# A change to a kernel

A Trainium2 kernel in Tile. Each change is traced through the code before it is run; then its result is given, and at the end why.

## The inputs

From the reference program:

~~~python
D_MODEL = 1024
BATCH = 1
SEQ = 256
DEPTH = 2
GRID_W = 64
CTX_LEN = 256
N_MIXERS = 2
N_A_LAYERS = (DEPTH + N_MIXERS - 1) // N_MIXERS
N_B_LAYERS = DEPTH // N_MIXERS
DN_ALPHA = (2.0 * DEPTH) ** 0.25
DN_BETA = (8.0 * DEPTH) ** -0.25
LN_EPS = 1e-5
CHUNK = 128
ROWS_PER_CHUNK = CHUNK // GRID_W
A_WIDTH = D_MODEL
A_HEADS = 8
A_GROUP = A_WIDTH // A_HEADS
GLA_HEADS = 4
GLA_DK = D_MODEL // 2 // GLA_HEADS
GLA_DV = D_MODEL // GLA_HEADS
GLA_QK = GLA_HEADS * GLA_DK
GLA_V = GLA_HEADS * GLA_DV
GLA_GATE_RANK = 16
GLA_TAU = 16.0
GLA_CHUNK = 64
GLA_IN = 2 * GLA_QK + 2 * GLA_V + 2 * GLA_GATE_RANK
PEER_HEADS = 8
PEER_NKEYS = 128
PEER_EXPERTS = PEER_NKEYS * PEER_NKEYS
PEER_QDIM = 128
PEER_HALF = PEER_QDIM // 2
PEER_TOPK = 16
PEER_BLOCK = 128
CHUNK_2 = 64
PE_DIM = 256
EPS = 1e-6
M_HEADS = 4
M_DK = 256
M_DV = 256
M_QK = M_HEADS * M_DK
M_V = M_HEADS * M_DV
CONV_K = 4
R_HEADS = 4
R_DK = 256
R_DV = 512
R_QK = R_HEADS * R_DK
R_V = R_HEADS * R_DV
def setup_inputs(seed=0):
    out = dict(first_inputs(seed))
    for name, value in second_inputs(seed + 1).items():
        if name != "x":
            out[name + "_2"] = value
    return out
def setup_inputs(seed=0):
    import zlib
    import numpy as np
    out = dict(_drawn_inputs(seed))
    spreads = {}
    factors = {'ctx': 3.191,
     'c_ctx': 4.461,
     'b_mod': 3.118,
     'a_norm_g': 8.0,
     'a_norm_b': 8.0,
     'a_b_s': 22.276,
     'b_w_gate': 2.992,
     'b_gate_bias': 8.0,
     'b_gn_g': 36.356,
     'conv_b_2': 8.0,
     'm_norm_g_2': 3.063,
     'r_norm_g_2': 2.778,
     'b_ff2_2': 3.299,
     'norm3_g_2': 14.737}
    for name, (base, spread) in spreads.items():
        noise = np.random.default_rng([zlib.crc32(name.encode()), seed]).standard_normal(out[name].shape)
        drawn = base * np.exp(spread * noise) if base else spread * noise
        out[name] = __import__('jax').numpy.asarray(drawn.astype(out[name].dtype))
    for name, factor in factors.items():
        out[name] = (out[name] * factor).astype(out[name].dtype)
    return out
~~~

## The kernel

This version passes the check below. Parts that the changes do not touch are left out, as marked.

~~~python
from contextlib import ExitStack
import numpy as np
import concourse.bass as bass
import concourse.tile as tile
import concourse.bacc as bacc
from concourse import mybir
from concourse.bass_utils import run_bass_kernel_spmd
F = mybir.dt.float32
R = mybir.dt.float32r
F16 = mybir.dt.float16
U32 = mybir.dt.uint32
U8 = mybir.dt.uint8
AF = mybir.ActivationFunctionType
OP = mybir.AluOpType
# ... lines 15 to 18 left out
RMS_EPS = 1e-6
# ... lines 20 to 23 left out
LOOK = 2
# ... lines 25 to 34 left out
NIL = Nil()
def drain(gen):
    for _ in gen:
        pass
def braid(main, n_main, side, n_side):
    done = 0.0
    for _ in main:
# ... lines 42 to 45 left out
    for _ in side:
        yield
class Body:
    def __init__(self, nc, tc, sb, ps, dram, order):
        self.nc, self.tc, self.sb, self.pp, self.dram = nc, tc, sb, ps, dram
        self.order = order
        self.dry = order is None
        self.asked = []
        self.cur = self.n_dma = self.n_split = self.live = self.ahead = 0
        self.raw, self.ready = {}, {}
        self.uid = 0
        self.mm, self.tr = nc.tensor.matmul, nc.tensor.transpose
        self.tick, self.due = 0, []
    def t(self, shape, dt=F, tag="", bufs=1):
        if self.dry:
            return NIL
        self.uid += 1
        return self.sb.tile(shape, dt, tag=tag, name=f"{tag}_{self.uid}", bufs=bufs)
    def p(self, shape, tag):
        if self.dry:
            return NIL
        self.uid += 1
        return self.pp.tile(shape, F, tag=tag, name=f"{tag}_{self.uid}", bufs={"acc": 4, "u": 2, "s": 2}[tag])
    def r4(self):
        return self.t([128, 1024], F, "r4", 3)
    def r2(self):
        return self.t([128, 512], F, "k2", 2)
    def r1(self):
        return self.t([128, 256], F, "k1", 6)
    def slot(self, shape, dt=F):
        return self.t(shape, dt, "H", 4)
    def act(self, out, in_, f=AF.Copy, **k):
        self.nc.scalar.activation(out, in_, f, **k)
    def row(self, name, off, n=1024, tile_=None):
        r = self.r4() if tile_ is None else tile_
        if not self.dry:
            a = self.dram[name]
            self.nc.sync.dma_start(r[:, :n], bass.AP(tensor=a.tensor, offset=a.offset + off, ap=[[0, 128], [1, n]]))
        return r
    def later(self, fn, n=1):
        if not self.dry:
            self.due.append((self.tick + n, fn))
    def settle(self, all_=True):
        while self.due and (all_ or any(t <= self.tick for t, _ in self.due)):
            now = [d for d in self.due if all_ or d[0] <= self.tick]
            self.due = [d for d in self.due if not (all_ or d[0] <= self.tick)]
            for _, fn in now:
                fn()
    def W(self, name, i, split=True):
        if self.dry:
            self.asked.append((name, i, split))
            return (NIL, NIL) if split else NIL
        assert self.order[self.cur] == (name, i, split)
        o = self.order
        while True:
            while self.n_dma < len(o) and self.live < 4:
                nm, j, _ = o[self.n_dma]
                raw = self.t([128, 1024], F, "raw", 4)
                self.nc.sync.dma_start(raw, self.dram[nm][j])
                self.raw[self.n_dma] = raw
                self.n_dma += 1
                self.live += 1
            if self.n_split < self.n_dma and self.ahead <= LOOK:
                raw = self.raw.pop(self.n_split)
                if not o[self.n_split][2]:
                    self.ready[self.n_split] = raw
                else:
                    h, l = self.t([128, 1024], R, "wh", 3), self.t([128, 1024], R, "wl", 3)
                    self.act(h, raw)
                    self.nc.vector.tensor_sub(l, raw, h.bitcast(F))
                    self.ready[self.n_split] = (h, l)
                    self.live -= 1
                    self.ahead += 1
                self.n_split += 1
                continue
            break
        if split:
            self.ahead -= 1
        else:
            self.live -= 1
        self.tick += 1
        self.settle(False)
        got = self.ready.pop(self.cur)
        self.cur += 1
        return got
    def mm_b(self, ps, w, x, n=128, cols=slice(None)):
        (wh, wl), (xh, xl) = w, x
        for k in range(8):
            a, b = wh[:, k * n:(k + 1) * n], wl[:, k * n:(k + 1) * n]
            self.mm(ps, a, xh[:, k, cols], start=k == 0, stop=False)
            self.mm(ps, a, xl[:, k, cols], start=False, stop=False)
            self.mm(ps, b, xh[:, k, cols], start=False, stop=k == 7)
    def mm_a(self, ps, w, xh, xl, start, stop):
        wh, wl = w
        for t in range(2):
            a, b = xh[:, t * 128:(t + 1) * 128], xl[:, t * 128:(t + 1) * 128]
            for d in range(2):
                self.mm(ps[t][d], a, wh[:, d * 512:(d + 1) * 512], start=start, stop=False)
            for d in range(2):
                self.mm(ps[t][d], a, wl[:, d * 512:(d + 1) * 512], start=False, stop=False)
            for d in range(2):
# ... lines 147 to 156 stand in the diff
        drain(self.gemm_a(*a, **k))
        return self.out
    def xt(self, src, dst, scale=None, shift=None, nk=8, off=0, tag="s"):
        v = self.nc.vector
        pend = None
        for j in range(nk // 2):
            ps = self.p([128, 2, 256], tag)
            for k in range(2):
                for t in range(2):
                    self.tr(ps[:, k, t * 128:(t + 1) * 128], src(t, 2 * j + k), self.ident)
            h, l = dst[0][:, 2 * j:2 * j + 2, off:off + 256], dst[1][:, 2 * j:2 * j + 2, off:off + 256]
            if scale is None:
                y = ps
            else:
                y = self.t([128, 2, 256], F, "k2", 2)
                for k in range(2):
                    s = scale(2 * j + k)
                    if shift is None:
                        v.tensor_scalar(y[:, k], ps[:, k], s, None, op0=OP.mult)
                    else:
                        v.tensor_scalar(y[:, k], ps[:, k], s, shift(2 * j + k), op0=OP.mult, op1=OP.add)
            self.act(h, y)
            if pend is not None:
                v.tensor_sub(*pend)
            pend = (l, y, h.bitcast(F))
            yield
        v.tensor_sub(*pend)
    def xt_tiles(self):
        return self.t([128, 8, 256], R, "xth"), self.t([128, 8, 256], R, "xtl")
    def rstd(self, out, var, eps, n=1):
        self.nc.vector.tensor_scalar(out, var, eps, None, op0=OP.add)
        self.nc.gpsimd.tensor_tensor(out, out, self.mhalf if n == 1 else self.mhalf4, op=OP.pow)
    def norm(self, x, n=1024):
        v = self.nc.vector
        nb = max(1, n // 512)
        st, mv = self.t([128, 2, 6], F, "st", 2), self.t([128, 2], F, "mv", 2)
# ... lines 193 to 210 left out
        self.col = self.t([128, self.n_col], F, "col")
# ... lines 212 to 216 left out
        self.xl, self.xc = self.t([128, 2, 1024], F, "xl"), self.t([128, 2, 1024], F, "xc")
        self.ident = self.cst[:, 0:128]
        self.upper = self.cst[:, 128:256]
# ... lines 220 to 231 left out
    def c(self, name, a=0, n=None):
        o, w = COLS[name]
        n = w - a if n is None else n
        return self.col[:, o + a:o + a + n]
    def mods(self, i, j, tag="s"):
        v = self.nc.vector
        ps = self.p([128, 256], tag)
        bias = self.k1()
# ... lines 240 to 246 left out
        row = self.k1()
# ... lines 248 to 252 left out
        tp = self.p([128, 2, 128], tag)
# ... lines 254 to 280 left out
    def mixer0(self):
# ... lines 282 to 285 left out
        xh, xl = self.slot([128, 8, 512], R), self.slot([128, 8, 512], R)
        drain(self.mods(0, 0))
        drain(self.mods(0, 1))
        for s in (0, 1):
            drain(self.xt(lambda t, k: X[s][:, t, k * 128:(k + 1) * 128], (xh, xl),
                          lambda k: self.mT[:, 0, 1, k, s:s + 1], lambda k: self.mT[:, 0, 0, k, s:s + 1], off=256 * s))
        V, U = self.slot([128, 4, 1024]), self.slot([128, 4, 1024])
        def group(name, g, x):
            ps = [self.p([128, 512], "acc") for _ in range(4)]
            for kp in range(4):
                wh, wl = self.W(name, g * 4 + kp)
                for k in range(2):
                    a, b = wh[:, k * 512:(k + 1) * 512], wl[:, k * 512:(k + 1) * 512]
                    for t in range(4):
                        c = slice(t * 128, (t + 1) * 128)
                        first, last = kp + k == 0, kp == 3 and k == 1
# ... lines 302 to 305 left out
        gr, br = self.row("a_g", 0), self.row("a_b", 0)
# ... lines 307 to 313 left out
        for t in range(4):
            mv, r = self.t([128, 2], F, "mv", 2), self.t([128, 1], F, "rs", 2)
# ... lines 316 to 320 left out
        drain(self.mods(0, 2))
# ... lines 322 to 333 left out
        for s in (0, 1):
            drain(self.xt(lambda t, k: U[:, 2 * s + t, k * 128:(k + 1) * 128], (uh, ul), off=256 * s, tag="u"))
        gs = [self.row_of(0, 2, s) for s in range(2)]
        for g in (0, 1):
# ... lines 338 to 345 left out
            if g == 0:
                drain(self.mods(0, 3))
                drain(self.mods(0, 4))
    def hat_xt(self, x, fold, space=None):
        if space is None:
            xt = self.xt_tiles()
        else:
            sp = self.slot([128, 2, 8, 256], R)
            xt = (sp[:, 0], sp[:, 1])
        yield from self.xt(lambda t, k: x[:, t, k * 128:(k + 1) * 128], xt, *fold)
        self.xt_out = xt
    def routing(self, li, x):
        v, nc, dry = self.nc.vector, self.nc, self.dry
        pk = {n: self.t([128, 256], F16, "pk" + n) for n in ("i1", "i2", "wh", "wl")}
        self.pk = pk
        v16 = self.t([128, 2, 8, 2, 16], F, "v16")
        iu = self.t([128, 2, 8, 2, 16], U32, "iu")
        tv = self.t([128, 2, 8, 16], F, "tv")
        tp = self.t([128, 2, 8, 16], U32, "tp")
        keys = self.t([128, 256], F, "keys")
# ... lines 366 to 424 left out
        vw = lambda a, pat, **k: a if dry else a.rearrange(pat, **k)
# ... lines 426 to 441 left out
        gf = self.t([128, 2, 256], F, "r4", 3)
# ... lines 443 to 458 left out
        I = []
# ... lines 460 to 489 left out
            v.tensor_sub(pk["wl"][:, c], ps[:, 2], pk["wh"][:, c])
# ... lines 491 to 493 left out
        for pr in range(n // 2):
# ... lines 495 to 503 left out
    def gate(self, piece, H):
# ... lines 505 to 520 left out
        def mult(t0, ps):
# ... lines 522 to 546 left out
        for i, _ in enumerate(main):
# ... lines 548 to 572 left out
    def peer(self, li, x, sides=None):
# ... lines 574 to 576 left out
        def with_side(gen, n, key):
            if key in sides:
                gen = braid(gen, n, *sides[key])
            drain(gen)
# ... lines 581 to 589 left out
        acc = self.accs()
# ... lines 591 to 596 left out
        g2 = self.gate(2, hs(2))
# ... lines 598 to 616 left out
    def gla_gates(self, x, wsp):
        nc, v = self.nc, self.nc.vector
        gw = self.k1()
# ... lines 620 to 623 left out
        ps = self.p([32, 256], "s")
        self.mm_b(ps, (gh, gl), x, n=32)
# ... lines 626 to 628 left out
        for d in range(2):
# ... lines 630 to 632 left out
            A, M = self.r4v(), self.r4v()
            for hp in range(2):
                ps = self.p([128, 2, 256], "s")
                for k in range(2):
                    h = 2 * hp + k
                    self.mm(ps[:, k], wg[:, h * 128:(h + 1) * 128], gT, start=True, stop=True)
                    bias = self.c("gbT", d * 4 + h, 1)
# ... lines 640 to 658 left out
    def k1(self):
        return self.t([128, 256], F, "k1", 6)
# ... lines 661 to 674 left out
    def gla_ctx(self, x):
        nc, v = self.nc, self.nc.vector
        A = self.slot([128, 5632])
# ... lines 678 to 680 left out
        self.S = self.t([128, 2, 4, 256], F, "xc")
# ... lines 682 to 688 left out
        ps = self.accs()
        gemm = self.gemm_a("bv", 0, x, ps=ps)
        for _ in range(3):
            next(gemm)
            yield
        for d in gates:
# ... lines 695 to 712 left out
            if d == 0:
                drain(gemm)
# ... lines 715 to 732 left out
    def gla_lat(self, x):
        nc, v = self.nc, self.nc.vector
        C = self.slot([128, 5632])
        view = lambda o, n, pat, **k: C[:, o:o + n] if self.dry else C[:, o:o + n].rearrange(pat, **k)
# ... lines 737 to 750 left out
        ps = self.accs()
# ... lines 752 to 802 left out
        drain(gv)
# ... lines 804 to 806 left out
        ps = self.run_a("br", 0, x)
# ... lines 808 to 813 left out
        cm = self.t([128, 2, 2, 128], U8, "k1", 6)
# ... lines 815 to 838 left out
        ps = self.accs()
        for h in range(4):
            a0, a1 = att(h, 0), att(h, 1)
            Q0, Q1 = K[0][1], K[1][1]
            for t in range(2):
# ... lines 844 to 852 left out
                for n, (l, j) in enumerate(todo):
                    self.mm(o, l, vh[j], start=False, stop=n == 2)
        for t in range(2):
            y = self.r4()
            self.head_norm([ps[t][h // 2][:, (h % 2) * 256:(h % 2 + 1) * 256] for h in range(4)], y, LN_EPS)
            v.tensor_mul(rr[:, t], rr[:, t], y)
        xt = self.xt_tiles()
        drain(self.xt(lambda t, k: rr[:, t, k * 128:(k + 1) * 128], xt))
        return self.run_a("bout", 0, xt)
    def head_norm(self, ps, out, eps, scale=None):
        v, n = self.nc.vector, len(ps)
        w = 1024 // n if n == 4 else 512
        st, mv = self.t([128, 4, 6], F, "hst", 2), self.t([128, 4, 2], F, "hmv", 2)
        for h in range(n):
            v.bn_stats(st[:, h], ps[h])
            v.bn_aggr(mv[:, h], st[:, h:h + 1])
        r, nb = self.t([128, 4], F, "hr", 2), self.t([128, 4], F, "hnb", 2)
        var = mv[:, :, 1]
        if scale is not None:
            v.tensor_mul(nb, var, scale)
            v.tensor_mul(nb, nb, scale)
            var = nb
        self.rstd(r, var, eps, 4)
        if scale is not None:
            v.tensor_mul(r, r, scale)
        v.scalar_tensor_tensor(nb, mv[:, :, 0], -1.0, r, op0=OP.mult, op1=OP.mult)
        w = None
        for h in range(n):
            o = out[h] if isinstance(out, list) else out[:, h * 256:(h + 1) * 256]
            if h % 2:
# ... lines 883 to 913 stand in the diff
            for k in range(8):
# ... lines 915 to 1033 stand in the diff
            for t in range(2):
# ... lines 1035 to 1090 stand in the diff
                v.tensor_mul(f, f, f)
                v.tensor_sub(l, f, h.bitcast(F))
                fq.append((h, l))
            if n >= 2:
# ... lines 1095 to 1118 stand in the diff
                o = x[:, t, c * 512:(c + 1) * 512]
                self.nc.vector.tensor_add(o, o, ps[t][c])
    def gated(self, ps, out, br, ng, f):
        v = self.nc.vector
        for t in range(2):
            for c in range(2):
                o = out[:, t, c * 512:(c + 1) * 512]
                v.tensor_add(o, ps[t][c], br[:, c * 512:(c + 1) * 512])
                self.act(o, o, f)
            if ng is not None:
                self.nc.gpsimd.tensor_tensor(out[:, t], out[:, t], ng, op=OP.mult)
    def scores(self, p, qk, h):
        for k in range(2):
            q, kk = qk[:, 2 * h + k, :], qk[:, 8 + 2 * h + k, :]
            self.mm(p[:, 0:256], kk[:, 0:128], q, start=k == 0, stop=k == 1)
        for k in range(2):
            q, kk = qk[:, 2 * h + k, :], qk[:, 8 + 2 * h + k, :]
            self.mm(p[:, 256:384], kk[:, 128:256], q[:, 128:256], start=k == 0, stop=k == 1)
N_IN = 12296
RV_OFF = 4096 + 8 + 2048
GM_OFF = RV_OFF + 4096
COLS = {}
def _cols(parts):
    o = 0
    out = []
    for n, a in parts:
        a = a.reshape(128, -1)
        COLS[n] = (o, a.shape[1])
        o += a.shape[1]
        out.append(a)
    return np.ascontiguousarray(np.concatenate(out, axis=1))
# ... lines 1150 to 1163 left out
def body(b, out):
# ... lines 1165 to 1173 left out
    drain(b.hat_xt(b.xc, b.fold(0, 3, 0, 1)))
# ... lines 1175 to 1182 left out
    acc = b.peer(0, b.xt_out, {"v0": (mods1((0, 5), (1, 0), (1, 1)), 30),
                               "v2": (braid(mods1((1, 2)), 10, late1(), 10), 10)})
    if STAGE == "cffn":
        for t in range(2):
            for d in range(2):
                b.act(b.xl[:, t, d * 512:(d + 1) * 512], acc[t][d])
        return dump(b.xl)
    def late2():
        yield from b.hat_xt(b.xc, b.fold(1, 0, 1, 1), True)
    sides = {"u0": (b.post(b.xc, acc, (0, 5, 1), None, 1), 30), "v0": (mods1((1, 3), (1, 4), (1, 5)), 30),
             "v2": (late2(), 8)}
    acc = b.peer(0, b.xt_out, sides)
    xc = b.xt_out
    ctx = b.gla_ctx(xc)
    post = b.post(b.xl, acc, (0, 5, 0), None, 0)
    drain(post)
    if STAGE == "xbhat":
        return dump(b.xl)
    drain(ctx)
    drain(b.hat_xt(b.xl, b.fold(1, 0, 1, 0)))
    b.affine(b.xl, 1, nc.gpsimd)
    ps = b.gla_lat(b.xt_out)
    drain(b.post(b.xl, ps, (1, 2, 0), None, 0))
    if STAGE == "xa1hat":
        return dump(b.xl)
    drain(b.hat_xt(b.xl, b.fold(1, 3, 2, 0)))
    b.affine(b.xl, 2, nc.gpsimd)
    acc = b.peer(1, b.xt_out)
    drain(b.post(b.xl, acc, (1, 5, 0), None, 0))
    b.affine(b.xl, 3, v)
    if STAGE == "xb1":
        return dump(b.xl)
    b.rot = b.t([128, 2048], F, "xc")
# ... lines 1216 to 1226 stand in the diff
    f32 = np.float32
    a["x"], a["ctx"] = _tiles(I["x"][0]), _tiles(I["ctx"][0])
    a["cT"] = np.ascontiguousarray(np.stack([_tcol(I["c"][0]), _tcol(I["c_ctx"])], axis=-1))
    bm = np.zeros((12, 4, 32, 256), f32)
    bm[:, :, 0] = bm[:, :, 1] = I["b_mod"].reshape(12, 4, 256)
    a["b_mod"] = bm.reshape(12, 128, 256)
    col = [("lngT", np.concatenate([_tcol(I["ln_g"][i, j]) for i in range(2) for j in range(2)], axis=1)),
           ("lnbT", np.concatenate([_tcol(I["ln_b"][i, j]) for i in range(2) for j in range(2)], axis=1)),
           ("bsT", I["a_b_s"][0].T),
# ... lines 1236 to 1243 stand in the diff
    for L in range(2):
        for j in range(2):
            bif[0:4, L * 2 + j] = b2[L, 4096 + 4 * j:4100 + 4 * j]
    col.append(("bif", bif))
    a["col"] = _cols(col)
    eye = np.eye(128, dtype=f32)
    r = np.arange(128)
    a["cst"] = np.ascontiguousarray(np.concatenate([
        eye, np.where(r[:, None] > r[None, :], f32(-1e30), f32(0)).astype(f32)], axis=1))
    a["iota"] = np.ascontiguousarray(np.broadcast_to(np.arange(128, dtype=f32), (128, 128)))
    for i in range(2):
        a[f"mod{i}"] = _kunits(I["w_mod"][i])
        a[f"wq{i}"] = _cunits(I["p_w_q"][i])
        a[f"u{i}"] = np.ascontiguousarray(I["p_u"][i].reshape(128, 128, 8, 128).transpose(1, 3, 2, 0)).reshape(128, 128, 1024)
        a[f"v{i}"] = np.ascontiguousarray(I["p_v"][i].reshape(128, 128, 1024).transpose(1, 0, 2))
    ky = np.zeros((2, 128, 256), f32)
    for i in range(2):
        for s in range(2):
            ky[i, s * 64:(s + 1) * 64, s * 128:(s + 1) * 128] = I["p_keys"][i, s].T
    a["keys"] = ky
    a["ain"], a["aout"] = _junits(I["a_w_in"][0]), _junits(I["a_w_out"][0])
    a["wsT"] = np.ascontiguousarray(I["a_w_s"][0].transpose(2, 0, 1))
    a["ln_g"], a["ln_b"] = I["ln_g"].reshape(-1), I["ln_b"].reshape(-1)
    a["a_g"], a["a_b"] = I["a_norm_g"].reshape(-1), I["a_norm_b"].reshape(-1)
    w = I["b_w_in"][0]
    a["bq"], a["bk"], a["bv"], a["br"] = _cunits(w[:, 0:512]), _cunits(w[:, 512:1024]), _kunits(w[:, 1024:2048]), _kunits(w[:, 2048:3072])
    a["bgl"] = np.ascontiguousarray(w[:, 3072:3104].reshape(8, 128, 32).transpose(1, 0, 2)).reshape(128, 256)
    wg = np.zeros((2, 32, 512), f32)
# ... lines 1272 to 1276 left out
    ns = np.zeros((128, 4, 128), f32)
    for h in range(4):
        ns[h, h] = -1.0
# ... lines 1280 to 1284 left out
    gam = [np.where(df >= 0, np.exp(np.maximum(df, 0) * lg[h]) / 16.0, 0.0) for h in range(4)]
# ... lines 1286 to 1288 left out
    for L in range(2):
# ... lines 1290 to 1304 left out
    dry = Body(NIL, NIL, NIL, NIL, NIL, None)
    dry.n_cst, dry.n_col = n_cst, n_col
    body(dry, NIL)
    nc = bacc.Bacc("TRN2", target_bir_lowering=False, num_devices=1)
    dram = {n: nc.dram_tensor(f"in_{n}", v.shape, F, kind="ExternalInput").ap() for n, v in a.items()}
    out = nc.dram_tensor("out", (128, 2, 1024), F, kind="ExternalOutput").ap()
    with tile.TileContext(nc) as tc, ExitStack() as st:
        sb = st.enter_context(tc.tile_pool(name="sb", bufs=1))
        ps = st.enter_context(tc.tile_pool(name="ps", bufs=1, space=bass.MemoryType.PSUM))
# ... lines 1314 to 1321 left out
~~~

## The check

Each version is built for the chip and then run in the instruction-level simulator with its race detector on. The run must end, and the outputs must be finite and agree with the reference within bounds. A version can fail by a data race, a semaphore race, a deadlock, NaN or inf, wrong values, a read of memory that it has not written, or a refusal by the build. The simulator fills memory that was never written with NaN and refuses most reads of bytes that still belong to an earlier tile. Tile gives a tile its slot at its first write; tiles of one tag take their slots in the order in which the code first writes them, while other ready work may be reordered; a deadlock over slots is found when the kernel is built.

## Change 1, to the kernel above

~~~diff
--- before.py
+++ after.py
@@ -147,10 +147,11 @@
                 self.mm(ps[t][d], b, wh[:, d * 512:(d + 1) * 512], start=False, stop=stop)
     def accs(self):
         return [[self.p([128, 512], "acc") for _ in range(2)] for _ in range(2)]
-    def gemm_a(self, name, first, x, kd=8, ps=None, split_x=None):
-        ps = self.accs() if ps is None else ps
+    def gemm_a(self, name, first, x, kd=8, ps=None):
         for k in range(kd):
-            self.mm_a(ps, self.W(name, first + k), x[0][:, k, :], x[1][:, k, :], k == 0, k == kd - 1)
+            w = self.W(name, first + k)
+            ps = self.accs() if ps is None else ps
+            self.mm_a(ps, w, x[0][:, k, :], x[1][:, k, :], k == 0, k == kd - 1)
             yield
         self.out = ps
     def run_a(self, *a, **k):
@@ -883,31 +884,48 @@
                 self.act(o, ps[h], AF.Identity, bias=nb[:, h:h + 1], scale=r[:, h:h + 1])
             else:
                 v.tensor_scalar(o, ps[h], mv[:, h, 0:1], r[:, h:h + 1], op0=OP.subtract, op1=OP.mult)
-    def rms(self, x):
-        xs = []
-        for t in range(2):
-            scr, y = self.r4(), self.r4()
-            ss = self.t([128, 1], F, "rs", 2)
-            self.act(scr, x[:, t], AF.Square, scale=1.0 / 32, accum_out=ss)
-            self.rstd(ss, ss, RMS_EPS)
-            self.nc.vector.tensor_scalar(y, x[:, t], ss, None, op0=OP.mult)
-            xs.append(y)
-        return xs
-    def rms_xt(self, x, name, L, xt):
-        xs = self.rms(x)
-        drain(self.xt(lambda t, k: xs[t][:, k * 128:(k + 1) * 128], xt, lambda k: self.c(name, L * 8 + k, 1)))
-        return xt
-    def block2(self, L, x):
+    def rms(self, x, g):
+        v, ys, ss = self.nc.vector, [], []
+        for t in range(2):
+            y, s = self.r4(), self.t([128, 1], F, "rs", 2)
+            self.act(y, x[:, t], AF.Square, scale=1.0 / 32, accum_out=s)
+            self.rstd(s, s, RMS_EPS)
+            ys.append(y)
+            ss.append(s)
+        for d in range(2):
+            c = slice(d * 512, (d + 1) * 512)
+            for t in range(2):
+                v.scalar_tensor_tensor(ys[t][:, c], x[:, t, c], ss[t], g[:, c], op0=OP.mult, op1=OP.mult)
+        return ys
+    def rms_xt(self, x, g, xt):
+        ys = self.rms(x, g)
+        return self.xt(lambda t, k: ys[t][:, k * 128:(k + 1) * 128], xt)
+    def fresh_a(self, name, first, xg, xt):
+        g = self.gemm_a(name, first, xt)
+        next(xg)
+        for _ in range(3):
+            next(xg)
+            next(g)
+            next(g)
+        drain(xg)
+        drain(g)
+        return self.out
+    def vw(self, a, pat, **k):
+        return a if self.dry else a.rearrange(pat, **k)
+    def steps(self, gen, n, gap=1):
+        def go():
+            if next(gen, self) is not self:
+                self.later(go, gap)
+        self.later(go, n)
+    def m_gates(self, L, xt):
         nc, v = self.nc, self.nc.vector
-        xt = self.rms_xt(x, "n1", L, self.xt_tiles())
-        def view(a_, o_, n_, pat_, **k):
-            return a_ if self.dry else a_[:, o_:o_ + n_].rearrange(pat_, **k)
         gw = self.k1()[:, 0:64]
         nc.sync.dma_start(gw, self.dram["gif"][L])
         gh, gl = self.t([128, 8, 8], R, "k1", 6), self.t([128, 8, 8], R, "k1", 6)
-        gf = gw if self.dry else gw.rearrange("p (k n) -> p k n", k=8)
+        gf = self.vw(gw, "p (k n) -> p k n", k=8)
         self.act(gh, gf)
         v.tensor_sub(gl, gf, gh.bitcast(F))
+        yield
         gp = self.p([4, 2, 256], "s")
         for s in range(2):
             c = slice(4 * s, 4 * s + 4)
@@ -915,119 +933,125 @@
                 self.mm(gp[:, s], gh[:, k, c], xt[0][:, k], start=k == 0, stop=False)
                 self.mm(gp[:, s], gh[:, k, c], xt[1][:, k], start=False, stop=False)
                 self.mm(gp[:, s], gl[:, k, c], xt[0][:, k], start=False, stop=k == 7)
-        ga, gb, gm_, gz, one = (self.k1()[0:4] for _ in range(5))
-        v.memset(one, 1.0)
+        yield
+        g2, g3 = self.t([4, 2, 256], F, "v16"), self.t([4, 2, 256], F, "iu")
+        ga, gz, gb, one = g2[:, 0], g2[:, 1], g3[:, 0], g3[:, 1]
         bi, bf = self.c("bif", L * 2, 1)[0:4], self.c("bif", L * 2 + 1, 1)[0:4]
+        nc.gpsimd.memset(one, 1.0)
         self.act(ga, gp[:, 1], AF.Abs, bias=bf)
         self.act(ga, ga, AF.Exp, scale=-1.0)
         self.act(ga, ga, AF.Ln, bias=1.0)
         v.tensor_scalar(gb, gp[:, 1], bf, 0.0, op0=OP.add, op1=OP.min)
+        yield
         v.tensor_sub(gb, gb, ga)
         v.tensor_tensor_scan(gz, one, gb, 0.0, op0=OP.mult, op1=OP.add)
         v.tensor_scalar(ga, gp[:, 0], bi, None, op0=OP.add)
         v.tensor_sub(ga, ga, gz)
-        v.tensor_tensor_scan(gm_, one, ga, 0.0, op0=OP.mult, op1=OP.max)
-        v.tensor_add(gz, gz, gm_)
+        v.tensor_tensor_scan(self.gm, one, ga, 0.0, op0=OP.mult, op1=OP.max)
+        v.tensor_add(gz, gz, self.gm)
+        yield
         tp = self.p([128, 2, 2, 4], "s")
         for j, a in enumerate((ga, gz)):
             for t in range(2):
                 self.tr(tp[:, j, t, :], a[:, t * 128:(t + 1) * 128], self.ident[0:4, 0:4])
-        aT, em = self.t([128, 2, 4], F, "aT"), self.t([128, 2, 4], F, "em")
-        v.tensor_copy(aT, tp[:, 0])
-        self.act(em, tp[:, 1], AF.Exp, scale=-1.0)
-        As = self.slot([128, 5632])
-        A, sT = view(As, 0, 4096, "p (n t) -> p n t", n=16), view(As, 4096, 1536, "p (h t) -> p h t", h=4)
-        for n in range(16):
-            ps = self.p([128, 256], "u")
-            self.mm_b(ps, self.W(f"cm{L}", n), xt)
-            cv, o = self.r2(), self.k1()
-            v.memset(cv[:, 0:3], 0.0)
+        v.tensor_copy(self.aT, tp[:, 0])
+        self.act(self.em, tp[:, 1], AF.Exp, scale=-1.0)
+        yield
+        for h in range(4):
+            p = self.p([128, 384], "s")
+            ns = self.rot[0:4, 1536 + h * 128:1536 + (h + 1) * 128]
+            self.mm(p[:, 0:256], ns, self.gm, start=True, stop=False)
+            self.mm(p[:, 0:128], self.ident, self.upper, start=False, stop=True)
+            self.mm(p[:, 256:384], ns, self.gm[:, 128:256], start=True, stop=False)
+            self.mm(p[:, 256:384], self.ident, self.upper, start=False, stop=True)
+            s = self.sT[:, h]
+            self.act(s[:, 0:256], p[:, 0:256], AF.Exp, bias=self.aT[:, 0, h:h + 1])
+            self.act(s[:, 256:384], p[:, 256:384], AF.Exp, bias=self.aT[:, 1, h:h + 1])
+            yield
+    def m_scores(self, A, h):
+        p = self.p([128, 384], "s")
+        self.scores(p, A, h)
+        s = self.sT[:, h]
+        self.later(lambda: self.nc.vector.scalar_tensor_tensor(s, p, 1.0 / 16, s, op0=OP.mult, op1=OP.mult))
+    def weighted(self, S, val, t):
+        ps = [self.p([128, val(0, 0).shape[-1]], g) for g in "uuss"]
+        for h in range(4):
+            if t == 0:
+                self.mm(ps[h], S[:, h, 0:128], val(0, h), start=True, stop=True)
+            else:
+                self.mm(ps[h], S[:, h, 128:256], val(0, h), start=True, stop=False)
+                self.mm(ps[h], S[:, h, 256:384], val(1, h), start=False, stop=True)
+        return ps
+    def m_out(self, mv, mo):
+        v = self.nc.vector
+        for t in range(2):
+            ps = self.weighted(self.sT, lambda j, h: mv[:, j, h, :], t)
+            yield
+            den = self.t([128, 4], F, "den", 2)
+            for h in range(4):
+                self.act(den[:, h:h + 1], ps[h][:, 256:257], AF.Abs)
+            v.tensor_tensor(den, den, self.em[:, t], op=OP.max)
+            v.reciprocal(den, den)
+            y = self.r4()
+            self.head_norm([p[:, 0:256] for p in ps], y, RMS_EPS, den)
+            yield
+            v.tensor_mul(mo[:, t], mo[:, t], y)
+            yield
+    def r_out(self, rv, rg):
+        v = self.nc.vector
+        for t in range(2):
+            ps = self.weighted(self.sR, lambda j, h: rv[:, j, h * 512:(h + 1) * 512], t)
+            yield
+            y1, y2 = self.r4(), self.r4()
+            self.head_norm(ps, [y1[:, 0:512], y1[:, 512:1024], y2[:, 0:512], y2[:, 512:1024]], RMS_EPS)
+            yield
+            v.tensor_mul(rg[:, t, 0:1024], rg[:, t, 0:1024], y1)
+            self.nc.gpsimd.tensor_tensor(rg[:, t, 1024:2048], rg[:, t, 1024:2048], y2, op=OP.mult)
+            yield
+    def block2(self, L, x):
+        nc, v = self.nc, self.nc.vector
+        vw = self.vw
+        xt = self.xt_tiles()
+        xg = self.rms_xt(x, self.row("n_g", (L * 3) * 1024), xt)
+        self.gm = self.t([4, 256], F, "keys")
+        self.aT, self.em = self.t([128, 2, 4], F, "aT"), self.t([128, 2, 4], F, "em")
+        As, B = self.slot([128, 5632]), self.slot([128, 4104])
+        A, self.sT = vw(As[:, 0:4096], "p (n t) -> p n t", n=16), vw(As[:, 4096:5632], "p (h t) -> p h t", h=4)
+        mv, mo = vw(B[:, 0:2056], "p (t h e) -> p t h e", t=2, h=4), vw(B[:, 2056:4104], "p (t e) -> p t e", t=2)
+        br = self.row("b_in", L * N_IN + 2048)
+        nc.gpsimd.memset(mv[:, :, :, 256:257], 1.0)
+        ps = self.fresh_a(f"kmv{L}", 0, xg, xt)
+        for t in range(2):
+            for c in range(2):
+                v.tensor_tensor(mv[:, t, 2 * c:2 * c + 2, 0:256], vw(ps[t][c], "p (h e) -> p h e", h=2),
+                                vw(br[:, c * 512:(c + 1) * 512], "p (h e) -> p h e", h=2), op=OP.add)
+        if not self.dry:
+            self.steps(self.m_gates(L, xt), 1)
+        def conv1(n, ps):
+            cv = self.r2()
+            nc.gpsimd.memset(cv[:, 0:3], 0.0)
             self.act(cv[:, 3:259], ps, AF.Identity, bias=self.c("bcm", L * 16 + n, 1))
+            self.later(lambda: conv2(n, cv))
+        def conv2(n, cv):
+            o = self.k1()
             w = lambda j: self.c("cw", (L * 4 + j) * 16 + n, 1)
             v.tensor_scalar(o, cv[:, 0:256], w(0), self.c("cb", L * 16 + n, 1), op0=OP.mult, op1=OP.add)
             for j in range(1, 4):
                 v.scalar_tensor_tensor(o, cv[:, j:j + 256], w(j), o, op0=OP.mult, op1=OP.add)
-            self.act(A[:, n, :], o, AF.Silu)
-        B = self.slot([128, 4104])
-        mv = view(B, 0, 2056, "p (t h e) -> p t h e", t=2, h=4)
-        mo = view(B, 2056, 2048, "p (t e) -> p t e", t=2)
-        v.memset(mv[:, :, :, 256:257], 1.0)
-        br = self.row("b_in", L * N_IN + 2048)
-        ps = self.run_a(f"kmv{L}", 0, xt)
-        for t in range(2):
-            for c in range(2):
-                o = mv[:, t, 2 * c:2 * c + 2, 0:256]
-                if not self.dry:
-                    v.tensor_tensor(o, ps[t][c].rearrange("p (h e) -> p h e", h=2),
-                                    br[:, c * 512:(c + 1) * 512].rearrange("p (h e) -> p h e", h=2), op=OP.add)
-        br = self.row("b_in", L * N_IN + 3072)
-        ng = self.row("mn_g", L * 1024)
+            self.later(lambda: self.act(A[:, n, :], o, AF.Silu))
+        for h in range(4):
+            for n in (2 * h, 2 * h + 1, 8 + 2 * h, 9 + 2 * h):
+                ps = self.p([128, 256], "u")
+                self.mm_b(ps, self.W(f"cm{L}", n), xt)
+                self.later(lambda n=n, ps=ps: conv1(n, ps))
+            self.later(lambda h=h: self.m_scores(A, h), 5)
+        br, ng = self.row("b_in", L * N_IN + 3072), self.row("mn_g", L * 1024)
         ps = self.run_a(f"kmo{L}", 0, xt)
         self.gated(ps, mo, br, ng, AF.Sigmoid)
-        nums = {}
-        DS = []
-        for h in range(4):
-            p = self.p([128, 384], "s")
-            ns = self.rot[0:4, 1536 + h * 128:1536 + (h + 1) * 128]
-            self.mm(p[:, 0:256], ns, gm_, start=True, stop=False)
-            self.mm(p[:, 0:128], self.ident, self.upper, start=False, stop=True)
-            self.mm(p[:, 256:384], ns, gm_[:, 128:256], start=True, stop=False)
-            self.mm(p[:, 256:384], self.ident, self.upper, start=False, stop=True)
-            Dm = self.t([128, 384], F, "k2", 2)
-            self.act(Dm[:, 0:256], p[:, 0:256], AF.Exp, bias=aT[:, 0, h:h + 1])
-            self.act(Dm[:, 256:384], p[:, 256:384], AF.Exp, bias=aT[:, 1, h:h + 1])
-            p = self.p([128, 384], "s")
-            self.scores(p, A, h)
-            s = sT[:, h]
-            v.scalar_tensor_tensor(s, p, 1.0 / 16, Dm, op0=OP.mult, op1=OP.mult)
-            DS.append(s)
-        for t in range(2):
-            ps = [self.p([128, 257], "acc") for _ in range(4)]
-            for h in range(4):
-                if t == 0:
-                    self.mm(ps[h], DS[h][:, 0:128], mv[:, 0, h, :], start=True, stop=True)
-                else:
-                    self.mm(ps[h], DS[h][:, 128:256], mv[:, 0, h, :], start=True, stop=False)
-                    self.mm(ps[h], DS[h][:, 256:384], mv[:, 1, h, :], start=False, stop=True)
-            den = self.t([128, 4], F, "den", 2)
-            for h in range(4):
-                self.act(den[:, h:h + 1], ps[h][:, 256:257], AF.Abs)
-            v.tensor_tensor(den, den, em[:, t], op=OP.max)
-            v.reciprocal(den, den)
-            y = self.r4()
-            self.head_norm([p[:, 0:256] for p in ps], y, RMS_EPS, den)
-            v.tensor_mul(mo[:, t], mo[:, t], y)
-        Ds = self.slot([128, 5632])
-        Dq, sR = view(Ds, 0, 4096, "p (n t) -> p n t", n=16), view(Ds, 4096, 1536, "p (h t) -> p h t", h=4)
-        cos, sin = self.rot[:, 1024:1280], self.rot[:, 1280:1536]
-        for n in range(8):
-            p1, p2 = self.p([128, 256], "u"), self.p([128, 256], "u")
-            self.mm_b(p1, self.W(f"cr{L}", 2 * n), xt)
-            self.mm_b(p2, self.W(f"cr{L}", 2 * n + 1), xt)
-            b1, b2 = (self.c("bcr", L * 16 + 2 * n + j, 1) for j in range(2))
-            o1, o2 = Dq[:, 2 * n, :], Dq[:, 2 * n + 1, :]
-            t1, t2 = self.k1(), self.k1()
-            v.scalar_tensor_tensor(t1, p1, b1, cos, op0=OP.add, op1=OP.mult)
-            v.scalar_tensor_tensor(t2, p2, b2, sin, op0=OP.add, op1=OP.mult)
-            v.tensor_sub(o1, t1, t2)
-            t1, t2 = self.k1(), self.k1()
-            v.scalar_tensor_tensor(t1, p1, b1, sin, op0=OP.add, op1=OP.mult)
-            v.scalar_tensor_tensor(t2, p2, b2, cos, op0=OP.add, op1=OP.mult)
-            v.tensor_add(o2, t1, t2)
-        Ym = self.slot([128, 2, 8, 256], R)
-        ym = (Ym[:, 0], Ym[:, 1])
-        drain(self.xt(lambda t, k: mo[:, t, k * 128:(k + 1) * 128], ym))
-        RS = []
-        for h in range(4):
-            p = self.p([128, 384], "s")
-            self.scores(p, Dq, h)
-            s = sR[:, h]
-            gam = self.rot[:, h * 256:(h + 1) * 256]
-            v.tensor_mul(s[:, 0:256], p[:, 0:256], gam)
-            v.tensor_mul(s[:, 256:384], p[:, 256:384], gam[:, 0:128])
-            RS.append(s)
+        if not self.dry:
+            self.steps(self.m_out(mv, mo), 1)
         rv = self.slot([128, 2, 2048])
-        rg = self.slot([128, 2, 2048])
+        Ym = None
         for g in range(2):
             br = self.row("b_in", L * N_IN + RV_OFF + g * 1024)
             ps = self.run_a(f"krv{L}", g * 8, xt)
@@ -1035,56 +1059,93 @@
                 for c in range(2):
                     o = slice(g * 1024 + c * 512, g * 1024 + (c + 1) * 512)
                     v.tensor_add(rv[:, t, o], ps[t][c], br[:, c * 512:(c + 1) * 512])
+            if g == 0:
+                Ds = self.slot([128, 5632])
+                Ym = self.slot([128, 2, 8, 256], R)
+                if not self.dry:
+                    self.steps(self.xt(lambda t, k: mo[:, t, k * 128:(k + 1) * 128], (Ym[:, 0], Ym[:, 1])), 1)
+        ym = (Ym[:, 0], Ym[:, 1])
+        Dq, self.sR = vw(Ds[:, 0:4096], "p (n t) -> p n t", n=16), vw(Ds[:, 4096:5632], "p (h t) -> p h t", h=4)
+        cos, sin = self.rot[:, 1024:1280], self.rot[:, 1280:1536]
+        def rope(n, p):
+            b1, b2 = (self.c("bcr", L * 16 + 2 * n + j, 1) for j in range(2))
+            for o, op, f1, f2 in ((Dq[:, 2 * n, :], OP.subtract, cos, sin), (Dq[:, 2 * n + 1, :], OP.add, sin, cos)):
+                t1, t2 = self.k1(), self.k1()
+                v.scalar_tensor_tensor(t1, p[:, 0], b1, f1, op0=OP.add, op1=OP.mult)
+                v.scalar_tensor_tensor(t2, p[:, 1], b2, f2, op0=OP.add, op1=OP.mult)
+                v.tensor_tensor(o, t1, t2, op=op)
+        def r_scores(h):
+            p = self.p([128, 384], "s")
+            self.scores(p, Dq, h)
+            def decay():
+                s, gam = self.sR[:, h], self.rot[:, h * 256:(h + 1) * 256]
+                v.tensor_mul(s[:, 0:256], p[:, 0:256], gam)
+                v.tensor_mul(s[:, 256:384], p[:, 256:384], gam[:, 0:128])
+            self.later(decay)
+        for h in range(4):
+            for n in (h, 4 + h):
+                p = self.p([128, 2, 256], "u")
+                for j in range(2):
+                    self.mm_b(p[:, j], self.W(f"cr{L}", 2 * n + j), xt)
+                self.later(lambda n=n, p=p: rope(n, p))
+            self.later(lambda h=h: r_scores(h), 3)
+        rg = self.slot([128, 2, 2048])
         for g in range(2):
-            br = self.row("b_in", L * N_IN + RV_OFF + 2048 + g * 1024)
-            ng = self.row("rn_g", L * 2048 + g * 1024)
+            br, ng = self.row("b_in", L * N_IN + RV_OFF + 2048 + g * 1024), self.row("rn_g", L * 2048 + g * 1024)
             ps = self.run_a(f"krg{L}", g * 8, xt)
             self.gated(ps, rg[:, :, g * 1024:(g + 1) * 1024], br, ng, AF.Silu)
-        for t in range(2):
-            ps = [self.p([128, 512], "acc") for _ in range(4)]
-            for h in range(4):
-                e = slice(h * 512, (h + 1) * 512)
-                if t == 0:
-                    self.mm(ps[h], RS[h][:, 0:128], rv[:, 0, e], start=True, stop=True)
-                else:
-                    self.mm(ps[h], RS[h][:, 128:256], rv[:, 0, e], start=True, stop=False)
-                    self.mm(ps[h], RS[h][:, 256:384], rv[:, 1, e], start=False, stop=True)
-            y1, y2 = self.r4(), self.r4()
-            self.head_norm(ps, [y1[:, 0:512], y1[:, 512:1024], y2[:, 0:512], y2[:, 512:1024]], RMS_EPS)
-            v.tensor_mul(rg[:, t, 0:1024], rg[:, t, 0:1024], y1)
-            nc.gpsimd.tensor_tensor(rg[:, t, 1024:2048], rg[:, t, 1024:2048], y2, op=OP.mult)
+        if not self.dry:
+            self.steps(self.r_out(rv, rg), 1)
+        br = self.row("b_in", L * N_IN + GM_OFF)
+        ps = self.run_a(f"kgm{L}", 0, xt)
+        self.settle()
         G = self.slot([128, 2, 2, 1024])
-        for j, nm in enumerate(("kgm", "kgr")):
-            br = self.row("b_in", L * N_IN + GM_OFF + j * 1024)
-            ps = self.run_a(f"{nm}{L}", 0, xt)
-            self.gated(ps, G[:, j], br, None, AF.Sigmoid)
+        self.gated(ps, G[:, 0], br, None, AF.Sigmoid)
         ps = self.run_a(f"kbm{L}", 0, ym)
         for t in range(2):
             for c in range(2):
                 o = G[:, 0, t, c * 512:(c + 1) * 512]
                 v.tensor_mul(o, o, ps[t][c])
         yh, yl = self.slot([128, 16, 256], R), self.slot([128, 16, 256], R)
-        drain(self.xt(lambda t, k: rg[:, t, k * 128:(k + 1) * 128], (yh, yl), nk=16))
+        if not self.dry:
+            self.steps(self.xt(lambda t, k: rg[:, t, k * 128:(k + 1) * 128], (yh, yl), nk=16), 1)
+        br = self.row("b_in", L * N_IN + GM_OFF + 1024)
+        ps = self.run_a(f"kgr{L}", 0, xt)
+        self.gated(ps, G[:, 1], br, None, AF.Sigmoid)
         ps = self.run_a(f"kbr{L}", 0, (yh, yl), kd=16)
-        for t in range(2):
-            for c in range(2):
+        for c in range(2):
+            for t in range(2):
                 o = G[:, 1, t, c * 512:(c + 1) * 512]
                 v.tensor_mul(o, o, ps[t][c])
                 v.tensor_add(o, o, G[:, 0, t, c * 512:(c + 1) * 512])
+        self.settle()
+        pp = self.pos_gemm(L)
         xm = self.xt_tiles()
-        drain(self.xt(lambda t, k: G[:, 1, t, k * 128:(k + 1) * 128], xm))
-        ps = self.run_a(f"kout{L}", 0, xm)
+        ps = self.fresh_a(f"kout{L}", 0, self.xt(lambda t, k: G[:, 1, t, k * 128:(k + 1) * 128], xm), xm)
         self.add_to(x, ps)
-        xt = self.rms_xt(x, "n2", L, self.xt_tiles())
+        xt = self.xt_tiles()
+        xg = self.rms_xt(x, self.row("n_g", (L * 3 + 1) * 1024), xt)
+        acc, fq, pre = self.accs(), [], []
+        next(xg)
+        pre = [(self.p([128, 256], "u"), self.W(f"cff{L}", n)) for n in range(2)]
+        for j in range(4):
+            next(xg, None)
+            for ps, (wh, wl) in pre:
+                for k in (2 * j, 2 * j + 1):
+                    a, b = wh[:, k * 128:(k + 1) * 128], wl[:, k * 128:(k + 1) * 128]
+                    self.mm(ps, a, xt[0][:, k], start=k == 0, stop=False)
+                    self.mm(ps, a, xt[1][:, k], start=False, stop=False)
+                    self.mm(ps, b, xt[0][:, k], start=False, stop=k == 7)
         br = self.row("b_ff2", L * 1024)
         for t in range(2):
             nc.gpsimd.tensor_tensor(x[:, t], x[:, t], br, op=OP.add)
-        acc = self.accs()
-        fq = []
         for n in range(34):
             if n < 32:
-                ps = self.p([128, 256], "u")
-                self.mm_b(ps, self.W(f"cff{L}", n), xt)
+                if n < 2:
+                    ps = pre[n][0]
+                else:
+                    ps = self.p([128, 256], "u")
+                    self.mm_b(ps, self.W(f"cff{L}", n), xt)
                 f, h, l = self.k1(), self.t([128, 256], R, "ah", 3), self.t([128, 256], R, "al", 3)
                 self.act(f, ps, AF.Relu, bias=self.c("bff", L * 32 + n, 1))
                 self.act(h, f, AF.Square)
@@ -1095,24 +1156,29 @@
                 h, l = fq.pop(0)
                 self.mm_a(acc, self.W(f"kff{L}", n - 2), h, l, n == 2, n == 33)
         self.add_to(x, acc)
-        pt = self.slot([128, 2, 2, 256], R)
-        pr = self.t([128, 2, 256], F, "k2", 2)
-        nc.sync.dma_start(pr, self.dram["pT"][L])
-        self.act(pt[:, 0], pr)
-        v.tensor_sub(pt[:, 1], pr, pt[:, 0].bitcast(F))
-        pp = self.slot([128, 2, 1024])
-        ps = self.run_a(f"kpe{L}", 0, (pt[:, 0], pt[:, 1]), kd=2)
-        for t in range(2):
-            for c in range(2):
-                self.act(pp[:, t, c * 512:(c + 1) * 512], ps[t][c])
-        xt = self.rms_xt(x, "n3", L, self.xt_tiles())
-        ps = self.run_a(f"kpg{L}", 0, xt)
+        xt = self.xt_tiles()
+        xg = self.rms_xt(x, self.row("n_g", (L * 3 + 2) * 1024), xt)
+        ps = self.fresh_a(f"kpg{L}", 0, xg, xt)
         for t in range(2):
             for c in range(2):
                 s, o = self.r2(), slice(c * 512, (c + 1) * 512)
                 self.act(s, ps[t][c], AF.Sigmoid)
                 v.tensor_mul(s, s, pp[:, t, o])
                 v.tensor_add(x[:, t, o], x[:, t, o], s)
+    def pos_gemm(self, L):
+        pr = self.t([128, 2, 256], F, "k2", 2)
+        self.nc.sync.dma_start(pr, self.dram["pT"][L])
+        ps = self.accs()
+        for k in range(2):
+            h, l = self.t([128, 256], R, "ah", 3), self.t([128, 256], R, "al", 3)
+            self.act(h, pr[:, k])
+            self.nc.vector.tensor_sub(l, pr[:, k], h.bitcast(F))
+            self.mm_a(ps, self.W(f"kpe{L}", k), h, l, k == 0, k == 1)
+        pp = self.slot([128, 2, 1024])
+        for t in range(2):
+            for c in range(2):
+                self.act(pp[:, t, c * 512:(c + 1) * 512], ps[t][c])
+        return pp
     def add_to(self, x, ps):
         for t in range(2):
             for c in range(2):
@@ -1216,11 +1282,9 @@
     nc.sync.dma_start(b.rot, b.dram["rot"])
     for L in range(2):
         b.block2(L, b.xl)
-    fg = b.row("final_g", 0)
-    xs = b.rms(b.xl)
+    ys = b.rms(b.xl, b.row("final_g", 0))
     for t in range(2):
-        v.tensor_mul(b.xl[:, t], xs[t], fg)
-        nc.sync.dma_start(out[:, t], b.xl[:, t])
+        nc.sync.dma_start(out[:, t], ys[t])
 def kernel(**I):
     I = {k: np.asarray(v) for k, v in I.items()}
     a = {}
@@ -1236,8 +1300,8 @@
            ("gbT", _tcol(I["b_gate_bias"][0].reshape(-1)))]
     b2 = I["b_in_2"]
     tc2 = lambda m: np.concatenate([_tcol(m[L]) for L in range(2)], axis=1)
-    col += [("n1", tc2(I["norm1_g_2"])), ("n2", tc2(I["norm2_g_2"])), ("n3", tc2(I["norm3_g_2"])),
-            ("bcm", tc2(b2[:, 0:2048])), ("bcr", tc2(b2[:, 4104:6152])), ("cb", tc2(I["conv_b_2"])),
+    a["n_g"] = np.stack([I[f"norm{j}_g_2"] for j in (1, 2, 3)], axis=1).reshape(-1)
+    col += [("bcm", tc2(b2[:, 0:2048])), ("bcr", tc2(b2[:, 4104:6152])), ("cb", tc2(I["conv_b_2"])),
             ("cw", np.concatenate([_tcol(I["conv_w_2"][L, j]) for L in range(2) for j in range(4)], axis=1)),
             ("bff", tc2(I["b_ff1_2"]))]
     bif = np.zeros((128, 4), f32)
~~~

### Trace

1. The diff, hunk by hunk.
- `gemm_a`: the "acc" PSUM tiles are requested after the first `W`; `split_x` goes.
- `rms`/`rms_xt`: the gain becomes a row in "r4" (3 slots). `fresh_a` and `steps` are new.
- `m_gates`, `m_scores`, `weighted`, `m_out`, `r_out`: deferred work on tags "s", "u", "v16", "iu", "keys", "k1", "r4".
- `block2`: new order over "H" (4 slots), plus deferred conv and rope.
- Tail: early `pos_gemm`, and two cff units fetched ahead (`pre`).
- `body` and host: output from `ys`, new `n_g`, columns n1 to n3 removed.

2. `gemm_a`. `w = self.W(name, first + k)` then `ps = self.accs() if ps is None else ps`. The second trip finds `ps` set, so all trips share one accumulator, and `start` is true at k=0 only. The printed caller with `ps=ps` keeps its tiles. Calls in left-out lines cannot be checked for `split_x`.

3. `rms`. Square with scale 1/32 accumulates sum(x²)/1024 into `s`, and y is scratch. Later `scalar_tensor_tensor(ys[t][:, c], x[:, t, c], ss[t], g[:, c], ...)` overwrites all 1024 columns in two halves. "r4" holds g, y0 and y1: three of three. The next row (`b_in`) takes g's slot, which frees after the four products and needs nothing from that row. "rs" holds two with bufs 2. `n_g` is stacked to (2,3,1024) and flattened, matching `(L * 3 + j) * 1024`.

4. `fresh_a`: does k read `xl` chunks not yet written? `xt` delays each low part by one yield. First `next(xg)`: high 0,1. Second: high 2,3 and low 0,1; then k=0,1 run. Fourth: low 4,5; then k=4,5. `drain(xg)` writes low 6,7 and `drain(g)` runs 6,7. Every chunk is written before it is read.

5. Dry and real weight order. `W` asserts its order. The `steps` generators are guarded by `not self.dry`, and `later` by its own test; none of the deferred functions calls `W`. The `pre` and `pos_gemm` calls run in both passes, so the lists agree.

6. `m_gates` starts one tick after kmv. Calls 1 to 5 give the split, matmuls, activations, scans and transposes; calls 6 to 9 write `sT` for h=0..3. For h=0 the fourth `cm` unit is tick 4, with conv1 at 5, conv2 at 6, Silu at 7, `m_scores` at 9 and the product at 10. `sT[:,0]` was written at tick 6. For h=3: last unit tick 16, scores 21, product 22, with `sT` from tick 9. kmo spans ticks 17 to 24, so all products precede `m_out`. The D matmuls and the two halves of `gp` share a bank, but each group ends before the next `start` there; the Trainium skill says `first_mm` clears bits and not data, so the finished half survives.

7. Small tiles. `g2` and `g3` are 2×256×4 = 2048 bytes per partition, exactly `v16` and `iu` at 2×8×2×16×4. `gm` is 1024 bytes, as `keys`. `one` is memset on GpSimd in SBUF before the scans. All scan operands start at partition 0, so there is no quadrant mismatch. GpSimd's new memsets touch only SBUF.

8. `m_out` and PSUM. `weighted` takes two "u" and two "s" tiles, each at most 512 fp32, one bank. It begins at tick 1 of krv0, after the last conv read "u". Six yields and an end use seven ticks out of krv0's eight. Its "r4" need is the krv row plus y per t: three. `r_out` in kgm uses the row plus y1 and y2: three; the t=1 pair waits on multiplications that need no new slot.

9. "H" by first write: B (memset), As, rv, Ym, Ds, rg, G, yh, yl, pp. Ds is requested before Ym but written later, at rope. B, As, rv and Ym fill four. Ds needs As, whose last reads are in `m_out`, emitted in krv0. rg needs B, whose last read is the Ym transpose: calls at ticks 1 to 5 of krv1. G needs rv or Ds; `r_out` ends at tick 7 of kgm and `self.settle()` precedes G. yh takes the other, and yl takes Ym, which frees after kbm, emitted before. pp takes rg after its transpose. No wait points forward.

10. Does kbr read yl too early? `nk=16` has eight yields, so nine calls; kgr gives eight ticks. Call 9, the last low pair, falls in the first `W` of kbr, where `settle(False)` precedes that unit's `mm_a`. The last pair is read at k=14,15, later still.

11. Rope and scores. For h the units n=h and 4+h fill indices 2h, 2h+1, 8+2h, 9+2h: exactly those `scores` reads. Rope runs one tick after the second unit, `r_scores` at three, decay at four. The signs match the removed form: p0·cos−p1·sin and p0·sin+p1·cos. The h=3 chain ends inside krg's 16 ticks. Lambdas bind `n=n, p=p, h=h`.

12. `pre`: a slot cycle on "wh"/"wl" (3 slots)? After `W` of kout 7, cff0 and cff1 are already split. `W(cff0)` splits cff2; `W(cff1)` emits a fourth split, which needs cff0's slot, while cff0's matmuls are emitted afterwards. Those matmuls need `xt` chunks and cff0's weights only. The transposes, high-part activations and subtractions for them take "s" PSUM and the single xth/xtl tiles, not wh, wl or raw. With other ready work free to pass the blocked split, they proceed, and the split follows. In strict program order on ScalarE it would stop, so this rests on that reordering.

13. The loop in `pre`: j=0 makes the second `next(xg, None)` call, giving low 0,1 before k=0,1; j=3 finishes the generator and low 6,7. The two "u" tiles are separate banks, so interleaved groups keep their bits. n=2 asks for a "u" tile after n=0's Relu is emitted.

14. xth/xtl with one slot: xm is written after kgr's matmuls on the old xt were emitted; the cff xt follows kout, and the kpg xt follows cff. `pos_gemm` uses two of three ah/al pairs, and pp stays in "H" until the end. `b_ff2` is added to x after the norm's reads are emitted, so Tile orders it.

15. Output: `ys[t]` is fully written by the products before the DMA. Columns shrink, and no printed line still reads n1, n2 or n3.

16. Forecast: no unwritten read, no forward slot wait on H, r4 or PSUM, and unchanged arithmetic. The riskiest access is the fourth "wh" write in `pre`, closed because cff0's `self.mm(ps, b, xt[0][:, k], ...)` depends on nothing behind that write. The version is expected to pass, with a build-time deadlock as the leading alternative.

Verdict before the run: it passes the check (chance of passing: 80 in 100).

### Result

The version deadlocked.

~~~text
DeadlockException: Deadlock detected!
Tile wh_6425_37647 (needed by I-37649, InstActivation from kernel.py::78) is waiting for a slot of tag 'wh' of pool 'sb' (bufs=3); all of that tag's slots are held by wh_6402_37571, wh_6405_37589, wh_6421_37640.
Tile raw_6427_37651 (needed by I-37652, InstDMACopy from kernel.py::104) is waiting for a slot of tag 'raw' of pool 'sb' (bufs=4); all of that tag's slots are held by raw_6401_37556, raw_6404_37575, raw_6407_37593, raw_6423_37644.
If the tiles on a line above must be live at the same time, raise bufs= for their tag or give some of them another tag.
  line 1375, in kernel: with tile.TileContext(nc) as tc, ExitStack() as st:
~~~

## Trying a fix

Step 12 names this cycle but wrongly trusts reordering. Three "wh" tiles are held: wh_6402, wh_6405 and wh_6421, which by the count of tiles are cff0, cff1 and cff2. The `pre` list calls `W` for cff1 before any cff0 matmul is emitted. That call finds `ahead` at 2 and splits cff3 into wh_6425, which needs cff0's slot. cff0's matmuls need later `xt` chunks, whose ScalarE writes follow the blocked I-37649 in the code; the reordering did not rescue them. raw_6427 waits behind that split, since raw_6407 holds cff3. The repair must fetch cff1, already split, without starting cff3. Counting one extra unit in `ahead` for that call does so, keeps both units interleaved with the transposes, and needs no more SBUF than three slots.

~~~diff
--- before.py
+++ after.py
@@ -1128,5 +1128,8 @@
         acc, fq, pre = self.accs(), [], []
         next(xg)
-        pre = [(self.p([128, 256], "u"), self.W(f"cff{L}", n)) for n in range(2)]
+        pre = [(self.p([128, 256], "u"), self.W(f"cff{L}", 0))]
+        self.ahead += 1
+        pre.append((self.p([128, 256], "u"), self.W(f"cff{L}", 1)))
+        self.ahead -= 1
         for j in range(4):
             next(xg, None)
~~~

For cff1, `ahead` is 3, so `W` splits nothing and returns the ready pair; afterwards it is 1, which matches cff2 alone. `W` for cff2 then splits cff3 and cff4 into the slots of cff0 and cff1, whose matmuls are all emitted by then. The order list is unchanged and no space is added. The remaining risk is another slot wait, a race or a wrong value later on, which the deadlock kept from showing. Chance of passing: 77 in 100.

The patched version passed the check.

The run confirms that the shorter look-ahead cures the deadlock for the check; the patched version was not run on a chip. Some unit names in the try are wrong. The loop calls `W` for cff2, then kff0, then cff3, so "splits cff3 into wh_6425" should name kff0, held in raw_6401, not raw_6407. The unit that the repair must not start is likewise kff0, not cff3. "`W` for cff2 then splits cff3 and cff4" should read kff0 and cff3. The patch gives up kff0's split before `pre`'s matmuls.

## Why change 1 failed

The deciding rule is a code rule: where an engine issues in strict program order, a split may not need the slot of a unit whose matmuls are emitted later, when those matmuls need work that stands behind the split on its own engine. It follows from the three "wh" slots, from LOOK = 2 and from `W`, which splits ahead before it returns. That later ready work did not get past the block is likely in-order issue on ScalarE; the message does not name that link.

The old loop ran `mm_b` directly after each `W`, so the split of the unit two places on in the `W` order needed only the slot of the unit before the current one, whose matmuls were already emitted.

On a chip. The build stops while the instructions are being ordered, so no program exists and nothing reaches a chip.

The trace in hindsight. Step 12 went wrong. It found the exact wait: "`W(cff1)` emits a fourth split, which needs cff0's slot, while cff0's matmuls are emitted afterwards." It then closed it with "With other ready work free to pass the blocked split, they proceed", although it had also written that strict order on ScalarE would stop. Work that "may be reordered" is a permission, not a guarantee, and no printed line made that reordering certain.

Step 16's "no forward slot wait on H, r4 or PSUM" left out "wh", where the forward wait was. Its claim that the cff0 matmul "depends on nothing behind that write" was false, since the later `self.act(h, y)` calls stand behind it. Step 4's `fresh_a` is different: it issues each unit's products before the next `W`, so its splits wait only on earlier matmuls.

The patched version leaves that order as it was and drops the extra split: with `ahead` raised for the second call, `W(cff1)` hands over a unit already split.

To carry over. When a change fetches several look-ahead units before using the first, count the units split at once against the tag's slots. If the extra split waits on matmuls emitted later, and those need later work on the split's own engine, do not let possible reordering close the cycle.
